# Key-row building for the last expert group: look-ahead depth, tile placement, and the schedule of the top-k lists of the second token group

A Trainium2 kernel in Tile, reviewed for correctness before it was run.

## The reference

~~~python
import math
import jax, jax.numpy as jnp
from jax import lax
import numpy as np
D_MODEL = 1024
BATCH = 1
SEQ = 512
DEPTH = 1
DEC_BATCH = 8
DEC_SEQ = 4
PAST_LEN = 4096
PAGE_SIZE = 128
MIX_WIDTH = D_MODEL
RET_WIDTH = MIX_WIDTH // 2
CONV_WIDTH = MIX_WIDTH - RET_WIDTH
RET_HEADS = 4
RET_DK = RET_WIDTH // RET_HEADS
RET_DV = RET_WIDTH // RET_HEADS
RET_CHUNK = 128
ROPE_BASE = 10000.0
CONV_K = 31
IN_WIDTH = 4 * RET_WIDTH + 2 * CONV_WIDTH
PEER_HEADS = 8
N_KEYS = 128
N_EXPERTS = N_KEYS * N_KEYS
PEER_DQ = 256
PEER_TOPK = 16
PEER_BLOCK = 128
ALPHA = (2.0 * DEPTH) ** 0.25
BETA = (8.0 * DEPTH) ** -0.25
LN_EPS = 1e-5
kernel_name = "hymba_retnet_conformer_peer_step"
def layer_norm(x, g, b):
    xf = x.astype(jnp.float32)
    mu = jnp.mean(xf, axis=-1, keepdims=True)
    var = jnp.mean(jnp.square(xf - mu), axis=-1, keepdims=True)
    y = (xf - mu) * lax.rsqrt(var + LN_EPS)
    return (y * g.astype(jnp.float32) + b.astype(jnp.float32)).astype(x.dtype)
def head_norm(x):
    xf = x.astype(jnp.float32)
    mu = jnp.mean(xf, axis=-1, keepdims=True)
    var = jnp.mean(jnp.square(xf - mu), axis=-1, keepdims=True)
    return ((xf - mu) * lax.rsqrt(var + LN_EPS)).astype(x.dtype)
def rope_tables(pos, dtype):
    inv_freq = ROPE_BASE ** (-jnp.arange(0, RET_DK, 2, dtype=jnp.float32) / RET_DK)
    ang = pos.astype(jnp.float32)[:, None] * inv_freq[None, :]
    return jnp.cos(ang)[:, None, :].astype(dtype), jnp.sin(ang)[:, None, :].astype(dtype)
def apply_rope(t, cos, sin):
    t1, t2 = t[..., : RET_DK // 2], t[..., RET_DK // 2:]
    return jnp.concatenate([t1 * cos - t2 * sin, t1 * sin + t2 * cos], axis=-1)
def retention(q, k, v, r0, log_gamma):
    b, t, h, _ = q.shape
    c = min(t, RET_CHUNK)
    n = t // c
    dt = q.dtype
    qc = q.reshape(b, n, c, h, RET_DK)
    kc = k.reshape(b, n, c, h, RET_DK)
    vc = v.reshape(b, n, c, h, RET_DV)
    i = jnp.arange(c, dtype=jnp.float32)
    rel = i[:, None] - i[None, :]
    lg = log_gamma[:, None, None]
    dmask = jnp.where(rel >= 0, jnp.exp(jnp.maximum(rel, 0.0) * lg), 0.0).astype(dt)
    decay_in = jnp.exp((i[None, :] + 1.0) * log_gamma[:, None]).astype(dt)
    decay_out = jnp.exp((c - 1.0 - i[None, :]) * log_gamma[:, None]).astype(dt)
    chunk_decay = jnp.exp(c * log_gamma)[:, None, None].astype(dt)
    scores = jnp.einsum('bnihd,bnjhd->bnhij', qc, kc) * dmask
    o_intra = jnp.einsum('bnhij,bnjhe->bnihe', scores, vc)
    kv = jnp.einsum('bnjhd,bnjhe,hj->bnhde', kc, vc, decay_out)
    def step(r, kv_n):
        return chunk_decay * r + kv_n, r
    r_final, r_prev = lax.scan(step, r0, jnp.moveaxis(kv, 1, 0))
    r_prev = jnp.moveaxis(r_prev, 0, 1)
    o_cross = jnp.einsum('bnihd,bnhde,hi->bnihe', qc, r_prev, decay_in)
    return (o_intra + o_cross).reshape(b, t, h, RET_DV), r_final
def conformer_conv(ca, cg, buf, dw_kernel, dw_bias, ln_g, ln_b):
    u = ca * jax.nn.sigmoid(cg)
    xpad = jnp.concatenate([buf, u], axis=1)
    y = lax.conv_general_dilated(
        xpad, dw_kernel[:, None, :], window_strides=(1,), padding='VALID',
        dimension_numbers=('NWC', 'WIO', 'NWC'), feature_group_count=CONV_WIDTH) + dw_bias
    y = jax.nn.silu(layer_norm(y, ln_g, ln_b))
    return y, xpad[:, -(CONV_K - 1):]
def peer(x2d, w_query, sub_keys_1, sub_keys_2, peer_u, peer_v):
    t = x2d.shape[0]
    nb = -(-t // PEER_BLOCK)
    xp = jnp.pad(x2d, ((0, nb * PEER_BLOCK - t), (0, 0))).reshape(nb, PEER_BLOCK, D_MODEL)
    def block(xb):
        q = (xb @ w_query).reshape(PEER_BLOCK, PEER_HEADS, PEER_DQ)
        q1, q2 = q[..., : PEER_DQ // 2], q[..., PEER_DQ // 2:]
        s1 = jnp.einsum('phd,hkd->phk', q1, sub_keys_1)
        s2 = jnp.einsum('phd,hkd->phk', q2, sub_keys_2)
        v1, i1 = lax.top_k(s1, PEER_TOPK)
        v2, i2 = lax.top_k(s2, PEER_TOPK)
        cand = (v1[..., :, None] + v2[..., None, :]).reshape(PEER_BLOCK, PEER_HEADS, PEER_TOPK * PEER_TOPK)
        sv, ci = lax.top_k(cand, PEER_TOPK)
        e1 = jnp.take_along_axis(i1, ci // PEER_TOPK, axis=-1)
        e2 = jnp.take_along_axis(i2, ci % PEER_TOPK, axis=-1)
        idx = e1 * N_KEYS + e2
        gate = jax.nn.softmax(sv.astype(jnp.float32), axis=-1).astype(xb.dtype)
        u = jnp.take(peer_u, idx, axis=0)
        act = jax.nn.gelu(jnp.einsum('phkd,pd->phk', u, xb), approximate=False)
        vv = jnp.take(peer_v, idx, axis=0)
        return jnp.einsum('phk,phkd->pd', gate * act, vv)
    out = lax.map(block, xp)
    return out.reshape(nb * PEER_BLOCK, D_MODEL)[:t]
def decoder_layer(x, r0, buf, cos, sin, log_gamma, w_in, b_in, dw_kernel, dw_bias,
                  conv_ln_g, conv_ln_b, w_out, ln1_g, ln1_b, w_query, sub_keys_1,
                  sub_keys_2, peer_u, peer_v, ln2_g, ln2_b):
    b, t, _ = x.shape
    proj = jnp.einsum('btd,de->bte', x, w_in) + b_in
    q, k, v, g, ca, cg = jnp.split(proj, 6, axis=-1)
    q = apply_rope(q.reshape(b, t, RET_HEADS, RET_DK), cos, sin)
    k = apply_rope(k.reshape(b, t, RET_HEADS, RET_DK), cos, sin) * (RET_DK ** -0.5)
    v = v.reshape(b, t, RET_HEADS, RET_DV)
    o, r_new = retention(q, k, v, r0, log_gamma)
    ret_out = jax.nn.silu(g) * head_norm(o).reshape(b, t, RET_WIDTH)
    conv_out, buf_new = conformer_conv(ca, cg, buf, dw_kernel, dw_bias, conv_ln_g, conv_ln_b)
    mix = jnp.einsum('bte,ed->btd', jnp.concatenate([ret_out, conv_out], axis=-1), w_out)
    x = layer_norm(ALPHA * x + mix, ln1_g, ln1_b)
    ffn = peer(x.reshape(b * t, D_MODEL), w_query, sub_keys_1, sub_keys_2, peer_u, peer_v)
    x = layer_norm(ALPHA * x + ffn.reshape(b, t, D_MODEL), ln2_g, ln2_b)
    return x, r_new, buf_new
def setup_inputs(seed: int = 0) -> dict:
    key = jax.random.key(seed)
    ks = jax.random.split(key, 24)
    def nrm(k, shape, scale):
        return jax.random.normal(k, shape, jnp.float32) * scale
    s_in = D_MODEL ** -0.5
    w_in = jnp.concatenate([
        nrm(ks[0], (DEPTH, D_MODEL, RET_WIDTH), s_in),
        nrm(ks[1], (DEPTH, D_MODEL, RET_WIDTH), s_in),
        nrm(ks[2], (DEPTH, D_MODEL, RET_WIDTH), s_in * BETA),
        nrm(ks[3], (DEPTH, D_MODEL, RET_WIDTH), s_in),
        nrm(ks[4], (DEPTH, D_MODEL, CONV_WIDTH), s_in),
        nrm(ks[5], (DEPTH, D_MODEL, CONV_WIDTH), s_in),
    ], axis=-1)
    return {
        "x_prompt": nrm(ks[6], (BATCH, SEQ, D_MODEL), 1.0),
        "x_sample": nrm(ks[7], (DEC_BATCH, DEC_SEQ, D_MODEL), 1.0),
        "state_retention": nrm(ks[8], (DEPTH, DEC_BATCH, RET_HEADS, RET_DK, RET_DV), 0.3),
        "cache_conv": nrm(ks[9], (DEPTH, DEC_BATCH, CONV_K - 1, CONV_WIDTH), 0.5),
        "w_in": w_in,
        "b_in": nrm(ks[10], (DEPTH, IN_WIDTH), 0.02),
        "dw_kernel": nrm(ks[11], (DEPTH, CONV_K, CONV_WIDTH), CONV_K ** -0.5),
        "dw_bias": nrm(ks[12], (DEPTH, CONV_WIDTH), 0.02),
        "conv_ln_g": 1.0 + nrm(ks[13], (DEPTH, CONV_WIDTH), 0.02),
        "conv_ln_b": nrm(ks[14], (DEPTH, CONV_WIDTH), 0.02),
        "w_out": nrm(ks[15], (DEPTH, MIX_WIDTH, D_MODEL), MIX_WIDTH ** -0.5 * BETA),
        "ln1_g": 1.0 + nrm(ks[16], (DEPTH, D_MODEL), 0.02),
        "ln1_b": nrm(ks[17], (DEPTH, D_MODEL), 0.02),
        "w_query": nrm(ks[18], (DEPTH, D_MODEL, PEER_HEADS * PEER_DQ), s_in),
        "sub_keys_1": nrm(ks[19], (DEPTH, PEER_HEADS, N_KEYS, PEER_DQ // 2), (PEER_DQ // 2) ** -0.5),
        "sub_keys_2": nrm(ks[20], (DEPTH, PEER_HEADS, N_KEYS, PEER_DQ // 2), (PEER_DQ // 2) ** -0.5),
        "peer_u": nrm(ks[21], (DEPTH, N_EXPERTS, D_MODEL), s_in),
        "peer_v": nrm(ks[22], (DEPTH, N_EXPERTS, D_MODEL), BETA * PEER_HEADS ** -0.5),
        "ln2_g": 1.0 + nrm(ks[23], (DEPTH, D_MODEL), 0.02),
        "ln2_b": nrm(jax.random.fold_in(key, 99), (DEPTH, D_MODEL), 0.02),
    }
def reference(x_prompt, x_sample, state_retention, cache_conv, w_in, b_in, dw_kernel,
              dw_bias, conv_ln_g, conv_ln_b, w_out, ln1_g, ln1_b, w_query, sub_keys_1,
              sub_keys_2, peer_u, peer_v, ln2_g, ln2_b):
    dt = x_prompt.dtype
    log_gamma = jnp.log(1.0 - 2.0 ** (-5.0 - jnp.arange(RET_HEADS, dtype=jnp.float32)))
    cos_p, sin_p = rope_tables(jnp.arange(x_prompt.shape[1]), dt)
    cos_s, sin_s = rope_tables(PAST_LEN + jnp.arange(x_sample.shape[1]), dt)
    bp = x_prompt.shape[0]
    yp, ys = x_prompt, x_sample
    ret_p, conv_p, ret_s, conv_s = [], [], [], []
    for l in range(DEPTH):
        params = (w_in[l], b_in[l], dw_kernel[l], dw_bias[l], conv_ln_g[l], conv_ln_b[l],
                  w_out[l], ln1_g[l], ln1_b[l], w_query[l], sub_keys_1[l], sub_keys_2[l],
                  peer_u[l], peer_v[l], ln2_g[l], ln2_b[l])
        r0 = jnp.zeros((bp, RET_HEADS, RET_DK, RET_DV), dt)
        buf0 = jnp.zeros((bp, CONV_K - 1, CONV_WIDTH), dt)
        yp, rp, cp = decoder_layer(yp, r0, buf0, cos_p, sin_p, log_gamma, *params)
        ys, rs, cs = decoder_layer(ys, state_retention[l], cache_conv[l], cos_s, sin_s, log_gamma, *params)
        ret_p.append(rp)
        conv_p.append(cp)
        ret_s.append(rs)
        conv_s.append(cs)
    return (yp, ys, jnp.stack(ret_p), jnp.stack(conv_p), jnp.stack(ret_s), jnp.stack(conv_s))
_drawn_inputs = setup_inputs
def setup_inputs(seed=0):
    import zlib
    import numpy as np
    out = dict(_drawn_inputs(seed))
    spreads = {}
    factors = {'dw_bias': 4.716,
     'conv_ln_g': 18.189,
     'conv_ln_b': 35.664,
     'ln2_g': 23.428,
     'ln2_b': 23.394}
    for name, (base, spread) in spreads.items():
        noise = np.random.default_rng([zlib.crc32(name.encode()), seed]).standard_normal(out[name].shape)
        drawn = base * np.exp(spread * noise) if base else spread * noise
        out[name] = __import__('jax').numpy.asarray(drawn.astype(out[name].dtype))
    for name, factor in factors.items():
        out[name] = (out[name] * factor).astype(out[name].dtype)
    return out
~~~

## The kernel before

This version passed the check below.

Parts that the change does not touch are left out, as marked.

~~~python
from contextlib import ExitStack
import numpy as np
import concourse.bass as bass
import concourse.tile as tile
from concourse import mybir
from concourse._compat import with_exitstack
F32 = mybir.dt.float32
F32R = mybir.dt.float32r
BF = mybir.dt.bfloat16
HF = mybir.dt.float16
I32 = mybir.dt.int32
U32 = mybir.dt.uint32
I16 = mybir.dt.int16
AF = mybir.ActivationFunctionType
OP = mybir.AluOpType
AX = mybir.AxisListType
PSUM = bass.MemoryType.PSUM
D = 1024
NP, NS = 512, 32
NT = NP + NS
SB, SQ = 8, 4
H, DH, C = 4, 128, 128
CW, CK = 512, 31
PH, NK, TK = 8, 128, 16
PAST = 4096
ALPHA = 2.0 ** 0.25
EPS = 1e-5
NR = NT - 128
NG2 = NS + 128
ND = NR - NG2
TB = 8
GS = 2.0 ** 13
KX = 48
K5 = 40
K4 = (56, 120)
UV = 4
FREE = 8
TB_AT = (31, 40, 56, 80)
SECOND = 34
TURN = (90, 92)
S_AT = 8
GATED = 116
EG = (32, 20, 44, 32)
E0S = (0, 32, 52, 96)
ROWS = [(a, TK // (a + 1)) for a in range(TK)]
NCAND = sum(n for _, n in ROWS)
def _consts():
    f = np.float32
    parts = {}
    pos = np.concatenate([np.arange(128), PAST + np.tile(np.arange(SQ), SB), np.arange(128, NP)]).astype(f)
    inv = (f(10000.0) ** (-np.arange(0, DH, 2, dtype=f) / f(DH))).astype(f)
    ang = (pos[None, :] * inv[:, None]).astype(f)
    cos, sin = np.cos(ang).astype(f), np.sin(ang).astype(f)
    parts["cos"] = np.concatenate([cos, cos], 0)
    parts["sin"] = np.concatenate([-sin, sin], 0)
    lg = np.log(1.0 - 2.0 ** (-5.0 - np.arange(H)))
    i = np.arange(C)
    mp = (i[:, None] <= i[None, :])[:, None, :] * (DH ** -0.5) * np.exp(-(i + 1.0)[:, None] * lg)[:, :, None]
    parts["mask_p"] = mp.reshape(128, -1)
    s = np.arange(NS)
    si, sb = s % SQ, s // SQ
    ms = ((sb[:, None] == sb[None, :]) & (si[:, None] <= si[None, :]))[:, None, :] * (DH ** -0.5)
    ms = ms * np.exp(-(si + 1.0)[:, None] * lg)[:, :, None]
    parts["mask_s"] = np.zeros((H, NS, H, NS))
    for h in range(H):
        parts["mask_s"][h, :, h] = ms[:, h]
    parts["mask_s"] = parts["mask_s"].reshape(128, -1)
    parts["kc_p"] = (DH ** -0.5) * np.exp((C - 1.0 - i)[:, None] * lg)
    parts["gq_p"] = np.exp((i + 1.0)[:, None] * lg)
    parts["gq2_p"] = np.exp(2 * (i + 1.0)[:, None] * lg)
    for n, v in (("kc_s", (DH ** -0.5) * np.exp((SQ - 1.0 - si)[:, None] * lg)),
                 ("gq_s", np.exp((si + 1.0)[:, None] * lg)), ("gq2_s", np.exp(2 * (si + 1.0)[:, None] * lg))):
        parts[n] = v.T.reshape(128, 1)
    parts["blk"] = np.tile((sb[:, None] == np.arange(SB)[None, :]) * 1.0, (H, 1))
    parts["ident"] = np.eye(128)
    parts["onesm"] = np.full((128, 128), 1.0 / CW)
    parts["eye32"] = np.tile(np.eye(32), (4, 1))
    late = ("ident",)
    off, arr = {}, []
    for part in (0, 1):
        names = [n for n in parts if (n in late) == bool(part)]
        cols = 0
        for n in names:
            off[n] = (part, cols, parts[n].shape[1])
            cols += parts[n].shape[1]
        arr.append(np.concatenate([parts[n].astype(f) for n in names], 1))
    return arr, off
(CONST, CONST2), COFF = _consts()
GAMMA = [1.0 - 2.0 ** (-5.0 - h) for h in range(H)]
@with_exitstack
def tile_step(ctx: ExitStack, tc: tile.TileContext, a, o):
    nc = tc.nc
    V, S, T, G = nc.vector, nc.scalar, nc.tensor, nc.gpsimd
    per = ctx.enter_context(tc.tile_pool(name="per", bufs=1))
    gp = ctx.enter_context(tc.tile_pool(name="gp", bufs=3))
    gw = ctx.enter_context(tc.tile_pool(name="gw", bufs=3))
    wps, right = ExitStack(), ExitStack()
    wp = wps.enter_context(tc.tile_pool(name="wp", bufs=4, side="right", reuse_waits="tile"))
    first = ExitStack()
    sel = [first.enter_context(tc.tile_pool(name="sel", bufs=2, side="right"))]
    scratch = [sel[0]]
    dr = ctx.enter_context(tc.tile_pool(name="dr", bufs=1, space=bass.MemoryType.DRAM))
    front = ExitStack()
    gx = front.enter_context(tc.tile_pool(name="gx", bufs=1, reuse_waits="tile"))
    fe = front.enter_context(tc.tile_pool(name="fe", bufs=1, reuse_waits="tile"))
    wk = front.enter_context(tc.tile_pool(name="wk", bufs=2, reuse_waits="tile"))
    ps = front.enter_context(tc.tile_pool(name="ps", bufs=5, space=PSUM, reuse_waits="tile"))
    ps0 = front.enter_context(tc.tile_pool(name="ps0", bufs=3, space=PSUM, reuse_waits="tile"))
# ... lines 109 to 111 left out
    def mmps():
        turn[0] += 1
        return banks[turn[0] % len(banks)].tile([128, 512], F32, name="mm")
    xt_v = a["xT"]
    lead2 = gp.tile([128, 2048], F32, name="g")
    xT0 = lead2[:, 0:8 * 160].rearrange("p (k t) -> p k t", k=8)
    cst = [fe.tile([128, CONST.shape[1]], F32, name="cst"), per.tile([128, CONST2.shape[1]], F32, name="cst2")]
# ... lines 119 to 121 left out
    cols = per.tile([128, 24 + 12 + 4 * CK], F32, name="cols")
# ... lines 123 to 125 left out
    def load_w(view, c0, places=(), after=None):
        ws = []
        for q in range(2):
            w = wp.tile([128, 8, 256], F32, name="w") if not places or places[q] is None else places[q]
            load = nc.sync.dma_start(w, view[c0 // 256 + q])
            if after is not None:
                behind(load, after)
            ws.append(w)
        return ws
    def load_win(blk):
        return load_w(a["w_in"], blk * 512)
    blk = fe.tile([128, 8 * (NR - NS) + 8 * NR], F32, name="blk")
# ... lines 138 to 146 left out
    def bc_row(name, src, n, pool=per, q=nc.scalar, after=None):
        t = pool.tile([128, n], F32, name=name)
        load = q.dma_start(t, bass.AP(tensor=src.tensor, offset=src.offset, ap=[[0, 128], [1, n]]))
        if after is not None:
            (await_ if q is nc.gpsimd else behind)(load, after)
        return t
    ln = []
    def shared():
        return per.tile([128, 2 * D], F32, name="ln")
# ... lines 156 to 164 left out
    def behind(ins, other):
        tc.add_manual_dep(ins.ins, other.ins.name, mybir.DependencyInfo(
            mybir.DependencyClass.NoSync, mybir.DependencyReason.DATA), reason="order")
    def await_(ins, other):
        tc.add_manual_dep(ins.ins, other.ins.name, mybir.DependencyInfo(
            mybir.DependencyClass.Sync, mybir.DependencyReason.DATA), reason="order")
    def small(name, shape, dt=F32, bufs=2):
        return wk.tile(shape, dt, name=name, bufs=bufs)
    iot = per.tile([128, NK, 2], HF, name="iot")
# ... lines 174 to 180 left out
    row = per.tile([128, NK], BF, name="row")
    G.iota(row, pattern=[[1, NK]], base=0, channel_multiplier=0, allow_small_or_imprecise_dtypes=True)
    unit_k = per.tile([128, 2], F32, name="unit_k")
    G.memset(unit_k[:, 0:1], 1.0)
    G.memset(unit_k[:, 1:2], float(NK))
    mhalf = per.tile([128, 1], F32, name="mhalf")
    G.memset(mhalf, -0.5)
    eps_c = per.tile([128, 1], F32, name="eps_c")
# ... lines 189 to 192 left out
    def pick(name, shape, dt=F32, bufs=2):
        return sel[0].tile(shape, dt, name=name, bufs=bufs if len(sel) < 2 else 1)
    u_p = fe.tile([128, 4, CK + NP], F32, name="u_p")
    G.memset(u_p[:, :, 0:CK - 1], 0.0)
    G.memset(u_p[:, :, CK - 1 + NP:], 0.0)
    dwt = fe.tile([128, 4, 4, 8], F32, name="dwt")
# ... lines 199 to 203 left out
    u_s = fe.tile([128, 4, SB, CK - 1 + SQ], F32, name="u_s")
    Rst = fe.tile([128, H, DH], F32, name="Rst")
# ... lines 206 to 214 left out
    def rope(w, blk, xT, n, col0, outs):
        for h in range(H):
            p = project(w, h, xT, 0, n)
            b = b_col[:, blk * 4 + h:blk * 4 + h + 1]
            B = small("ropeB", [128, 416], bufs=1)[:, :n]
            for to, of in ((slice(0, 64), slice(64, 128)), (slice(64, 128), slice(0, 64))):
                ins = S.activation(B[to], p[of], AF.Identity, bias=b[of])
            for c0, c1, dst in outs:
                V.scalar_tensor_tensor(dst[:, h], p[:, c0:c1], b, cc("cos")[:, col0 + c0:col0 + c1], op0=OP.add,
# ... lines 224 to 228 left out
    def glu(wcg, wca, xT, n, p0, s0=None, ms=range(4)):
        first = None
        for m in ms:
            p = project(wcg, m, xT, 0, n)
            sg = small("sg", [128, 416], bufs=1)
            ins = S.activation(sg[:, :n], p, AF.Sigmoid, bias=b_col[:, 20 + m:21 + m])
            first = first or ins
            p = project(wca, m, xT, 0, n)
            bca = b_col[:, 16 + m:17 + m]
            L = n if s0 is None else s0
            V.scalar_tensor_tensor(u_p[:, m, CK - 1 + p0:CK - 1 + p0 + L], p[:, 0:L], bca, sg[:, 0:L],
                                   op0=OP.add, op1=OP.mult)
            if s0 is not None:
                c = slice(s0, s0 + NS)
                V.scalar_tensor_tensor(u_s[:, m, :, CK - 1:], p[:, c].rearrange("p (b i) -> p b i", b=SB), bca,
                                       sg[:, c].rearrange("p (b i) -> p b i", b=SB), op0=OP.add, op1=OP.mult)
        return first
    def silu_gate(w, xT, n, outs, table):
        for m in range(4):
            p = project(w, m, xT, 0, n)
            b = b_col[:, 12 + m:13 + m]
            if table:
                for c0, c1, dst in outs:
                    S.activation(dst[:, m], p[:, c0:c1], AF.Silu, bias=b)
                continue
            sg = small("sg", [128, 416], bufs=1)
            S.activation(sg[:, :n], p, AF.Sigmoid, bias=b)
            for c0, c1, dst in outs:
                V.scalar_tensor_tensor(dst[:, m], p[:, c0:c1], b, sg[:, c0:c1], op0=OP.add, op1=OP.mult)
    def conv(y, L, p0):
        for m in range(4):
            S.activation(y[:, m], u_p[:, m, p0:p0 + L], AF.Identity, bias=dwb[:, m:m + 1], scale=dw[:, m, 0:1])
            for k in range(1, CK):
                V.scalar_tensor_tensor(y[:, m], u_p[:, m, p0 + k:p0 + k + L], dw[:, m, k:k + 1], y[:, m],
                                       op0=OP.mult, op1=OP.add)
    def tap_rows(m, L, p0, place):
        w = L + CK - 3
        rows = place[:, 0:4 * w].rearrange("p (g t) -> p g t", g=4)
        for g in range(4):
            for j in range(4):
                S.activation(rows[j * 32:j * 32 + 32, g], u_p[g * 32:g * 32 + 32, m, p0 + j:p0 + j + w], AF.Copy)
        taps = small("taps", [128, 32, 32], bufs=1)
        V.tensor_tensor(taps, cc("eye32").unsqueeze(1).to_broadcast([128, 32, 32]),
                        dwt[:, m].rearrange("p g k -> p (g k)").unsqueeze(2).to_broadcast([128, 32, 32]), op=OP.mult)
        return rows, taps.rearrange("p (g k) c -> p g k c", g=4)
    def conv_taps(y, m, L, rows, taps):
        p = mmps()
        for k in range(8):
            for g in range(4):
                T.matmul(p[g * 32:g * 32 + 32, :L], taps[:, g, k], rows[:, g, 4 * k:4 * k + L], start=(k == 0),
                         stop=(k == 7))
            if k % 2:
                yield
        S.activation(y[:, m], p[:, :L], AF.Identity, bias=dwb[:, m:m + 1])
    def conv_s(y, after):
        yp = y.rearrange("p m (b i) -> p m b i", b=SB)
# ... lines 285 to 293 left out
    def conv_norm(y, n):
# ... lines 295 to 303 left out
        rs = small("ropeB", [128, 416], bufs=1)
        S.activation(rs[:, :n], pv[:, :n], AF.Sqrt, bias=eps_c)
        V.reciprocal(rs[:, :n], rs[:, :n])
        for m in range(4):
            last = V.tensor_mul(y[:, m, :n], y[:, m, :n], rs[:, :n])
            S.activation(y[:, m, :n], y[:, m, :n], AF.Silu, bias=cg_b[:, m:m + 1], scale=cg_g[:, m:m + 1])
        return last
    bv = [None]
    def project_v(w, xT, c0, v=None):
# ... lines 313 to 316 left out
        if v is None:
            v = fe.tile([128, 512], F32, name="v", bufs=4)
        V.tensor_add(v, p, bv[0])
        return v
    def project_vs(w, xT, c0, after):
# ... lines 322 to 328 left out
        v = fe.tile([128, 512], F32, name="v", bufs=4)
# ... lines 330 to 333 left out
    def head_norm(po, kind, nh):
# ... lines 335 to 346 left out
        for h in range(nh):
            S.activation(on[:, h * DH:(h + 1) * DH], po[:, h * DH:(h + 1) * DH], AF.Identity, bias=nb[:, h:h + 1],
                         scale=rs[:, h:h + 1])
        return on
    def gate_heads(on, gT, c0):
# ... lines 352 to 355 left out
    def k_tokens(kT, c0):
# ... lines 357 to 360 left out
        for h in range(H):
            S.activation(kt[:, h * DH:(h + 1) * DH], pt[:, h * DH:(h + 1) * DH], AF.Copy, scale=cc("kc_p")[:, h:h + 1])
        return kt
    def scores(qT, kT, c0):
# ... lines 365 to 378 left out
    def advance(chunk, kt, v):
# ... lines 380 to 383 left out
        if chunk == 0:
            S.activation(Rst.rearrange("p h d -> p (h d)"), pk, AF.Copy)
        else:
            for h in range(H):
                V.scalar_tensor_tensor(Rst[:, h], Rst[:, h], float(GAMMA[h] ** C), pk[:, h * DH:(h + 1) * DH],
# ... lines 389 to 393 left out
    def retain_s(qT, kT, v, gT):
        n = NS
        flat = lambda t: t.rearrange("p h t -> p (h t)")
        rows = [slice(h * n, (h + 1) * n) for h in range(H)]
        pa = mmps()
        for h in range(H):
# ... lines 400 to 457 left out
    def layer_norm(t, n, g, b, src=None, table=False):
        st = gw.tile([128, 2, 6], F32, name="lst", bufs=3)
        mv = gw.tile([128, 2], F32, name="lmv", bufs=3)
# ... lines 461 to 464 left out
        rs = gw.tile([128, 1], F32, name="lrs", bufs=3)
# ... lines 466 to 518 left out
    def keys_or_scratch():
        return scratch[0].tile([128, 2 * D], F32, name="keys", bufs=1)
    keys = []
    def load_keys(q=nc.scalar, after=None, pool=None):
        room = pool.tile([128, 2 * D], F32, name="keys") if pool else keys_or_scratch()
# ... lines 524 to 534 left out
    def key_scores(heads, sb, p0=0):
# ... lines 536 to 541 left out
        S.activation(sb.rearrange("p s k -> p (s k)"), p[p0:p0 + len(heads) * w, :2 * NK], AF.Copy)
    def retrieve(score_of, hs, n, E, gate, e0, later=None):
        nh = len(hs)
        vf = pick("vf", [128, 2, nh, 2, TK])
# ... lines 546 to 592 left out
    def fresh(q_of):
        def score_of(h):
            sb = pick("score", [128, 2, NK])
            key_scores([(h, lambda s: q_of(h, s))], sb)
            return sb
# ... lines 598 to 601 left out
    def gather(x1, idx, gate, acc, slots):
        late = len(slots) == 128 and x1 is not x1_0
        for k in slots:
            if x1 is x1_0:
                pools = (gp, gp, gp, gx, per) if k < K5 else (gp, gp, gp, gx) if k < KX else (gp, gp, gp, per)
                if KX <= k < K4[0] or k >= K4[1]:
                    pools = (gp,)
            elif late:
                pools = (gp, gp, gp, per if k < FREE else gx2[0]) if k < 60 else (gp, gp, gp, gx2[0], bx)
            else:
                pools = (gp, gp, gp, per) if k < len(slots) - 4 else (gp,)
            pool = pools[k % len(pools)]
            t = shared() if pool is per else pool.tile([128, 2 * D], F32, name="g")
            at = step(k) if late and k >= FREE else -1
            while at >= len(marks):
                yield
            fetch = G.indirect_dma_start(out=t, out_offset=None, in_=a["uv"],
                                         in_offset=bass.IndirectOffsetOnAxis(ap=idx[:, k:k + 1], axis=0))
            if at >= 0:
                tc.add_manual_dep(fetch.ins, marks[at].ins.name, mybir.DependencyInfo(
                    mybir.DependencyClass.Sync, mybir.DependencyReason.DATA), reason="pace")
            act = gw.tile([128, 2], F32, name="act")
# ... lines 624 to 628 left out
            elif at >= 0:
                behind(dot, fence[0])
            if late and "rows" in steps:
                behind(dot, steps["rows"])
            dots.append(dot)
            wgt = gw.tile([128, 1], F32, name="wgt")
            gate_ = S.activation(act[:, 1:2], act[:, 0:1], AF.Gelu)
            if x1 is x1_0 and k >= GATED and "scores" in steps:
                behind(gate_, steps["scores"])
            S.activation(wgt, act[:, 1:2], AF.Copy, scale=gate[:, k:k + 1])
            v = t[:, D:]
            if k == slots[0]:
                S.activation(acc, v, AF.Copy, scale=wgt)
            else:
                V.scalar_tensor_tensor(acc, v, wgt, acc, op0=OP.mult, op1=OP.add)
            yield
# ... lines 645 to 651 left out
    def run(*gens):
        live = list(gens)
        while live:
            for g in list(live):
                for _ in range(g[1]):
# ... lines 657 to 659 left out
    x1_0 = per.tile([128, D], F32, name="x1_0")
    x1_dram = dr.tile([NG2, D], F32, name="x1_dram")
    E0 = per.tile([128, PH, TK], F32, name="E0")
    GT0 = per.tile([128, PH, TK], F32, name="GT0")
    I0 = per.tile([128, PH * TK], I32, name="I0")
    acc0 = per.tile([128, D], F32, name="acc")
    GSP = {"s": (32, 4), "b": (128, 1)}
    Eg, GTg, Ig = {}, {}, {}
    for g, (w_, r_) in GSP.items():
        Eg[g] = per.tile([128, PH // r_, TK], F32, name=f"E{g}")
        GTg[g] = per.tile([128, PH // r_, TK], F32, name=f"GT{g}")
        Ig[g] = per.tile([128, PH // r_ * TK], I32, name=f"I{g}")
    e1T = per.tile([128, ND], F32, name="e1T")
    e1H = per.tile([128, ND], HF, name="e1H")
    e2T = per.tile([128, ND], HF, name="e2T")
    gtT = per.tile([128, 2, ND], HF, name="gtT")
    n = NR
    lead = gp.tile([128, 4, 4, 128], F32, name="g")
# ... lines 678 to 681 left out
    samples = fe.tile([128, 4, 4, NS], F32, name="samples")
# ... lines 683 to 687 left out
    W0[2] = load_w(a["w_in"], 2 * 512, [t.rearrange("p (k e) -> p k e", k=8) for t in (
        gx.tile([128, 2 * D], F32, name="g"), per.tile([128, 8 * n], F32, name="x1T")[:, 0:2 * D])])
    gated = glu(W0[5], W0[4], xT0, 160, 0, 128)
    G.iota(iot, pattern=[[1, NK], [0, 2]], base=0, channel_multiplier=0, allow_small_or_imprecise_dtypes=True)
    bv[0] = bc_row("b_v", a["b_in"][:, 1024:1536], 512, fe, after=gated)
    for m in range(4):
# ... lines 694 to 709 left out
    x1T0 = gp.tile([128, 8, 128], F32, name="g")
    xr = fe.tile([128, D], F32, name="xr0")
# ... lines 712 to 717 left out
    scaled = per.tile([128, 128], F32, name="scaled")
    S.activation(scaled, ident, AF.Copy, scale=ALPHA)
    mix_norm(x1_0, 128, x1T0, 0, [x1_0[:, 0:512], x1_0[:, 512:]])
    g0_gates = GT0.rearrange("p h k -> p (h k)")
    advance(0, k_tokens(k0, 0), v0)
    states = fe.tile([128, D], F32, name="states")
    states6 = fe.tile([128, D], F32, name="xr0")
    for b, place in ((0, states), (6, states6)):
        behind(load_states(b, place.rearrange("p (b h e) -> p b h e", b=2, h=H)), lastk)
    xT = per.tile([128, 8, n], F32, name="x1T")
# ... lines 728 to 731 left out
    for h0 in range(0, PH, 2):
        w = load_w(a["w_query"], h0 * 256)
        qq = small("qe", [128, 4, 128], bufs=1)
        for hs in ([h0], [h0 + 1]) if h0 == 0 else ([h0, h0 + 1],):
            for h in hs:
                for s in range(2):
                    m = (h - h0) * 2 + s
                    S.activation(qq[:, m], project(w, m, x1T0, 0, 128), AF.Copy)
            retrieve(fresh(lambda h, s: qq[:, (h - h0) * 2 + s]), hs, 128, E0, GT0, hs[0],
                     led and (lambda ins: behind(ins, led[0])))
            ss = slice(hs[0] * TK, (hs[-1] + 1) * TK)
            c = V.tensor_copy(I0[:, ss], E0.rearrange("p h k -> p (h k)")[:, ss])
            led = led or [c]
    conv_s(yS, normed)
    now = tc.cur_priority
# ... lines 747 to 750 left out
    tc.cur_priority = now
    first.close()
    qp = ExitStack()
    qs0 = qp.enter_context(tc.tile_pool(name="qp", bufs=1, side="right", reuse_waits="tile")).tile([128, 4, n], F32, name="qs")
    scratch[0] = right.enter_context(tc.tile_pool(name="kp", bufs=1, side="right", reuse_waits="tile"))
# ... lines 756 to 763 left out
    def later_conv(y, L, p0):
        room = [blk[:, j * 2048:(j + 1) * 2048] for j in range(2)]
        rows = {}
        for m in range(4):
            glu(W0[5], wca, xT, L, p0, ms=[m])
            yield
            if m == 1:
                rows[0] = tap_rows(0, L, p0, room[0])
            if m == 2:
                yield from conv_taps(y, 0, L, *rows[0])
        w = load_win(2)
        for m in range(1, 4):
            rows[m] = tap_rows(m, L, p0, room[m % 2])
            vs.append(project_v(w, xT, 128 * (m - 1)))
            yield
            yield from conv_taps(y, m, L, *rows[m])
    banks[:] = [ps]
    r = slice(NS, n)
# ... lines 782 to 811 left out
    def mix_b(c0, m, after=None):
        mix_norm(xrs[c0], m, x1T, c0, pms[c0], after)
        if c0 < NG2:
            nc.sync.dma_start(x1_dram[c0:min(c0 + m, NG2)], xrs[c0][:min(m, NG2 - c0)])
    norm_rows("ln1")
    gate_heads(ons[1], gT, NS)
# ... lines 818 to 827 left out
    xrs[0], pms[0] = fe.tile([128, D], F32, name="xr0"), None
# ... lines 829 to 831 left out
    mix_a(NS + 2 * C, fe.tile([128, D], F32, name="states"))
# ... lines 833 to 851 left out
    uvp = ctx.enter_context(tc.tile_pool(name="uvp", bufs=UV, reuse_waits="tile"))
    gap = ctx.enter_context(tc.tile_pool(name="gap", bufs=1, reuse_waits="tile"))
    GW = {2: gap.tile([128, EG[2], ND], F32, name="Ga")}
    bx = ctx.enter_context(tc.tile_pool(name="bx", bufs=1, reuse_waits="tile"))
    bsel = ctx.enter_context(tc.tile_pool(name="bsel", bufs=1))
    left = ExitStack()
    rp = left.enter_context(tc.tile_pool(name="rp", bufs=1, reuse_waits="tile"))
    sel[0] = left.enter_context(tc.tile_pool(name="sel", bufs=2))
    rk = left.enter_context(tc.tile_pool(name="rk", bufs=1, reuse_waits="tile"))
    leftp = ExitStack()
    pq = leftp.enter_context(tc.tile_pool(name="pq", bufs=4, space=PSUM, reuse_waits="tile"))
    psp = [leftp.enter_context(tc.tile_pool(name="psp", bufs=4, space=PSUM, reuse_waits="tile"))]
    banks[:] = [pq]
    def places(e, ne):
        g = max(i for i in range(4) if E0S[i] <= e)
        return GW[g][:, e - E0S[g]:e - E0S[g] + ne]
    def place(e):
        return places(e, 1)[:, 0]
    def scores_of(e, ne=1):
        sp = psp[0].tile([128, 2, ND], F32, name="sp")
        for i in range(ne):
            u = uvp.tile([128, D], F32, name="uv").rearrange("p (k e) -> p k e", k=8)
            nc.sync.dma_start(u, a["ut"][e + i])
            for k in range(8):
                mm = T.matmul(sp[:, i], u[:, k], x1T[:, k, NG2:], start=(k == 0), stop=(k == 7), skip_group_check=True)
        return (sp[:, 0:ne] if ne > 1 else sp[:, 0]), mm
    eg = rp.tile([128, 4, PH, TK], F32, name="eg")
    sb = bx.tile([128, 2 * D], F32, name="g").rearrange("p (h s k) -> p h s k", h=PH, s=2)
    ss_ = bsel.tile([128, 2, 2, NK], F32, name="ss")
    qs = {}
    q_at = lambda c0, w: lambda h, s: qs[h // 2][:, h % 2 * 2 + s, c0:c0 + w]
    DG = ((0, 128), (128, ND - 128))
    qs1 = rk.tile([128, 4, n], F32, name="qs")
# ... lines 885 to 906 left out
    for g, (c0, m) in enumerate(DG):
        ef = eg[:m, g].rearrange("p h k -> p (h k)")
        ei = rp.tile([128, 128], I32, name="ei")[:m]
        V.tensor_copy(ei, ef)
        V.tensor_scalar(ei, ei, NK - 1, None, op0=OP.bitwise_and)
        e1 = rp.tile([128, 128], F32, name="e1", bufs=2)[:m]
        V.tensor_copy(e1, ei)
        e2 = ef
        V.tensor_sub(e2, ef, e1)
        V.tensor_scalar(e2, e2, 1.0 / NK, None, op0=OP.mult)
        p = mmps().rearrange("p (q t) -> p q t", q=4)
        for q, t in enumerate((e1, e2, eg[:m, 2 + g].rearrange("p h k -> p (h k)"))):
            mm = T.transpose(p[:, q, :m], t, ident[:m, :m])
            if q == 0:
                behind(mm, turned[g])
        gr = rp.tile([128, 128], F32, name="gr", bufs=2)[:, :m]
        S.activation(gr, p[:, 2, :m], AF.Copy, scale=GS)
        cs = slice(c0, c0 + m)
        S.activation(e1T[:, cs], p[:, 0, :m], AF.Copy, scale=-1.0)
        S.activation(e1H[:, cs], p[:, 0, :m], AF.Copy)
        S.activation(e2T[:, cs], p[:, 1, :m], AF.Copy)
        for q in range(2):
            V.tensor_copy(gtT[:, q, cs], gr)
            if q < 1:
                V.tensor_sub(gr, gr, gtT[:, q, cs])
    def topk_of(g, score_of, h0, nh, n, later=None):
        retrieve(score_of, range(h0, h0 + nh), n, Eg[g], GTg[g], h0, later)
        ss = slice(h0 * TK, (h0 + nh) * TK)
        V.tensor_copy(Ig[g][:, ss], Eg[g].rearrange("p h k -> p (h k)")[:, ss])
    w_, r_ = GSP["s"]
    keys_done = early_keys(TURN[1], E0S[3])
    gbs = ExitStack()
    gb = gbs.enter_context(tc.tile_pool(name="gb", bufs=1, side="right", reuse_waits="tile"))
    GW[0] = gb.tile([128, EG[0], ND], F32, name="Gb")
    left.close()
    leftp.close()
    psp[:] = [ctx.enter_context(tc.tile_pool(name="psc", bufs=2, space=PSUM, reuse_waits="tile"))]
    pbs = ExitStack()
    pdn = [pbs.enter_context(tc.tile_pool(name="pbd", bufs=3, space=PSUM, reuse_waits="tile"))]
    sel[:] = [bsel, True]
    dw_ = ctx.enter_context(tc.tile_pool(name="dw_", bufs=3, reuse_waits="tile"))
    gc = ctx.enter_context(tc.tile_pool(name="gc", bufs=1, reuse_waits="tile"))
    GW[1] = gc.tile([128, EG[1], ND], F32, name="Gc")
    def pairs_of(x, t1):
        return x[:, t1:t1 + TB].rearrange("p (a b) -> p a b", b=2).unsqueeze(2)
    def build(bt, e0, ne, nt, ahead=False):
        def rows(t1):
            A = bt.tile([128, TB * NK], HF, name="A", bufs=2 if ahead else 3)
            if t1 // TB % 2:
                A = A.rearrange("p (a k b) -> p a k b", b=2, k=NK)
                V.tensor_tensor(A, iot.unsqueeze(1).to_broadcast([128, TB // 2, NK, 2]),
                                pairs_of(e1H, t1).to_broadcast([128, TB // 2, NK, 2]), op=OP.is_equal)
                A = [A[:, t // 2, :, t % 2] for t in range(TB)]
            else:
                A = A.rearrange("p (t k) -> p t k", t=TB)
                for t in range(TB):
                    S.activation(A[:, t], row, AF.Abs, bias=e1T[:, t1 + t:t1 + t + 1])
                S.activation(A, A, AF.Relu, bias=1.0, scale=-1.0)
                A = [A[:, t] for t in range(TB)]
            M = bt.tile([128, TB // 2, ne, 2], HF, name="M", bufs=1)
            V.tensor_tensor(M, iot[:, e0:e0 + ne].unsqueeze(1).to_broadcast([128, TB // 2, ne, 2]),
                            pairs_of(e2T, t1).to_broadcast([128, TB // 2, ne, 2]), op=OP.is_equal)
            B = bt.tile([128, 2, TB // 2, ne, 2], HF, name="B")
            for q in range(2):
                made = V.tensor_tensor(B[:, q], M, pairs_of(gtT[:, q], t1).to_broadcast([128, TB // 2, ne, 2]), op=OP.mult)
            if ahead and t1 < nt:
                steps["rows"] = made
            return A, B
        unit, gate, ready = max(nt, TB), [], []
        for u in range(0, ND, unit):
            while len(ready) * TB < u + unit:
                ready.append(rows(len(ready) * TB))
            if ahead and u == 0:
                gate.append((yield))
            for t in range(u, u + unit):
                if t % nt == 0:
                    bank = pdn[0].tile([128, nt, ne if ahead else 128], F32, name="mm")
                    pt = bank[:, :, :ne]
                    if t == 0 and not ahead:
                        keep_busy(24, bank.rearrange("p t e -> p (t e)"), keys_done)
                A, B = ready[t // TB]
                for q in range(2):
                    mm = T.matmul(pt[:, t % nt], A[t % TB], B[:, q, t % TB // 2, :, t % 2], start=(q == 0),
                                  stop=(q == 1))
                    if t == q == 0 and gate:
                        behind(mm, gate[0])
                if t % nt == nt - 1:
                    while ahead and len(ready) * TB < min(ND, u + 2 * unit):
                        ready.append(rows(len(ready) * TB))
                    yield pt, slice(t - nt + 1, t + 1), mm
    def s_stage(e, n=ND):
        (sp, mm), G_ = scores_of(e), place(e)
        W = dw_.tile([128, ND], F32, name="W")
        S.activation(W[:, :n], sp[:, :n], AF.Gelu)
        if n < ND:
            S.activation(G_[:, n:], sp[:, n:], AF.Gelu)
        V.tensor_mul(G_[:, :n], G_[:, :n], W[:, :n])
        return mm
    def first_keys():
        with tc.tile_pool(name="bt", bufs=2, reuse_waits="tile") as bt:
            done, units = 0, ND // TB
            for pt, ts, mm in build(bt, 0, E0S[3], TB):
                part = lambda e0, e1: pt[:, :, e0:e1].rearrange("p t e -> p e t")
                to = lambda e0, e1: places(e0, e1 - e0)[:, :, ts]
                cuts = sorted({0, done, EG[0], E0S[2], E0S[3]})
                for e0, e1 in zip(cuts, cuts[1:]):
                    if e0 < done or e0 >= E0S[2]:
                        last = V.scalar_tensor_tensor(to(e0, e1), part(e0, e1), 1.0 / GS, to(e0, e1), op0=OP.mult,
                                                      op1=OP.mult)
                    else:
                        S.activation(to(e0, e1), part(e0, e1), AF.Copy, scale=1.0 / GS)
                while done < E0S[2] * (ts.stop // TB) // units:
                    s_stage(done, ts.stop)
                    done += 1
# ... lines 1021 to 1023 left out
    def last_keys():
        with tc.tile_pool(name="bt", bufs=2, reuse_waits="tile") as bt:
            b = build(bt, E0S[3], EG[3], 16, True)
            next(b)
            got = b.send((yield))
            while got:
                pt, ts, _ = got
                S.activation(GW[3][:, :, ts], pt.rearrange("p t e -> p e t"), AF.Copy, scale=1.0 / GS)
                yield
                got = next(b, None)
    def v_row(e):
        vt = uvp.tile([128, D], F32, name="uv")
        nc.sync.dma_start(vt, a["uv"][e * NK:(e + 1) * NK, D:])
        return vt
    def v_products(e, vt, b, qs=(0, 1)):
        W = place(e)
        return [T.matmul(pB[b][q], W[:, b * 128:(b + 1) * 128], vt[:, q * 512:(q + 1) * 512], start=False,
                         stop=(e == NK - 1), skip_group_check=True) for q in qs]
    def v_stage(e):
        vt = v_row(e)
        for b in range(2):
            mm = v_products(e, vt, b)[-1]
        marks.append(mm)
    def phases():
        b = last_keys()
# ... lines 1049 to 1054 left out
        gd = ctx.enter_context(tc.tile_pool(name="gd", bufs=1, side="right", reuse_waits="tile"))
        GW[3] = gd.tile([128, EG[3], ND], F32, name="Gd")
        more = iter(range(E0S[3], NK))
        for e in range(E0S[1], E0S[3]):
            v_stage(e)
            if SECOND <= e < SECOND + ND // 8:
                if (e - SECOND) % 2 == 0:
                    b.send(marks[-1] if e == SECOND else None)
            elif e >= SECOND:
                marks.append(s_stage(next(more)))
            yield
        for _ in b:
            pass
        for e in more:
            marks.append(s_stage(e))
        for e in range(E0S[3], NK - UV):
            v_stage(e)
            yield
        ends = [(e, v_row(e)) for e in range(NK - UV, NK)]
        last = None
        for b, qs in ((0, (0, 1)), (1, (0,)), (1, (1,))):
            for e, vt in ends:
                ps_ = v_products(e, vt, b, qs)
                if last is not None:
                    for p in ps_:
                        behind(p, last)
                if e % 2 and not (b and e < NK - 1):
                    marks.append(ps_[-1])
                yield
            last = ps_[-1]
    def step(k):
        return k * 19 // 16
    def lists_b(i):
        if i not in listed:
            last = dots[-1]
            listed.append(i)
            topk_of("b", lambda h: sb[:, h], i * 2, 2, 128, lambda ins: behind(ins, last))
    def fetched():
        def room():
            return gp.tile([128, 2 * D], F32, name="g")[:, :D]
# ... lines 1095 to 1097 left out
        x1s = per.tile([128, D], F32, name="x1_0")
        for b in range(r_):
            nc.scalar.dma_start(x1s[b * w_:(b + 1) * w_], x1_dram[0:w_])
        ac = per.tile([128, D], F32, name="acc")
        for k, _ in enumerate(gather(x1s, Ig["s"], GTg["s"].rearrange("p h k -> p (h k)"), ac, range(PH // r_ * TK))):
            if k in TB_AT:
                lists_b(TB_AT.index(k))
            yield
        norm_rows("ln2")
# ... lines 1107 to 1112 left out
        x1b = per.tile([128, D], F32, name="x1_0")
        nc.scalar.dma_start(x1b, x1_dram[NS:NG2])
        ac = per.tile([128, D], F32, name="acc")
        for k, _ in enumerate(gather(x1b, Ig["b"], GTg["b"].rearrange("p h k -> p (h k)"), ac, range(128))):
            if len(dots) - 128 in TB_AT:
                lists_b(TB_AT.index(len(dots) - 128))
            if len(dots) - 128 == 60:
                norm_rows("ln2")
            yield
        finish(x1b, [ac[:, 0:512], ac[:, 512:]], 128, [(0, 128, o[0][0, 128:256])], room(), True, nc.scalar)
        yield
    for _ in gather0:
        pass
    fence.append(first_keys())
    pbs.close()
    pdn[0] = ctx.enter_context(tc.tile_pool(name="pdn", bufs=2, space=PSUM, reuse_waits="tile"))
    pacc = ctx.enter_context(tc.tile_pool(name="pacc", bufs=1, space=PSUM, reuse_waits="tile"))
    pB = [[pacc.tile([128, 512], F32, name=f"pB{b}{q}") for q in range(2)] for b in range(2)]
# ... lines 1131 to 1133 left out
    gx2.append(ctx.enter_context(tc.tile_pool(name="gx2", bufs=1, reuse_waits="tile")))
    run((phases(), 1), (fetched(), 1))
    for b in range(2):
        t = gp.tile([128, 2 * D], F32, name="g")[:, :D]
# ... lines 1138 to 1141 left out
_OUTS = [((1, 512, 1024), 'float32'), ((8, 4, 1024), 'float32'), ((1, 1, 4, 128, 128), 'float32'),
         ((1, 1, 30, 512), 'float32'), ((1, 8, 4, 128, 128), 'float32'), ((1, 8, 30, 512), 'float32')]
def layouts(inputs):
# ... lines 1145 to 1152 left out
    arr = {
# ... lines 1154 to 1157 left out
        "cache_conv": i["cache_conv"], "cacheT": i["cache_conv"][0].transpose(2, 0, 1),
        "ut": i["peer_u"][0].reshape(NK, NK, 8, 128).transpose(1, 3, 2, 0),
        "uv": np.concatenate([i["peer_u"][0], i["peer_v"][0]], 1).reshape(NK, NK, 2 * D).transpose(1, 0, 2).reshape(NK * NK, -1),
    }
    return {k: np.ascontiguousarray(v) for k, v in arr.items()}
def kernel(**inputs):
# ... lines 1164 to 1167 left out
    for name, v in layouts(inputs).items():
        arrays[f"in_{name}_dram"] = v
        args[name] = nc.dram_tensor(f"in_{name}_dram", v.shape, mybir.dt.from_np(v.dtype), kind="ExternalInput").ap()
    outs = []
    for n, (shape, dtype) in enumerate(_OUTS):
        dt = mybir.dt.from_np(np.dtype(dtype))
        outs.append(nc.dram_tensor(f"out_{n}_dram", shape, dt, kind="ExternalOutput").ap())
    with tile.TileContext(nc, schedule_with_timeline_sim=True) as tc:
        tile_step(tc, args, outs)
    r = _run(nc, [arrays], core_ids=[0])
    return tuple(r.results[0][f"out_{n}_dram"] for n in range(len(_OUTS)))
~~~

## The change

While the last group of expert keys is built beside the V products, the one-hot key rows `A` should be ready one block earlier, so that the tensor engine does not wait for them. Row building is split into `keys_of`, which makes `A`, and `rows`, which makes `M` and `B` and keeps `A` one block ahead. The third `A` buffer costs no new SBUF: every third block takes the `ss` slot of `bsel`, whose score tile has the same byte size. The two later top-k lists move to slots 48 and 88 to suit the new load on the vector engine.

~~~diff
--- before.py
+++ after.py
@@ -34,9 +34,9 @@
 K5 = 40
 K4 = (56, 120)
 UV = 4
 FREE = 8
-TB_AT = (31, 40, 56, 80)
+TB_AT = (31, 40, 48, 88)
 SECOND = 34
 TURN = (90, 92)
 S_AT = 8
 GATED = 116
@@ -949,31 +949,36 @@
     GW[1] = gc.tile([128, EG[1], ND], F32, name="Gc")
     def pairs_of(x, t1):
         return x[:, t1:t1 + TB].rearrange("p (a b) -> p a b", b=2).unsqueeze(2)
     def build(bt, e0, ne, nt, ahead=False):
-        def rows(t1):
-            A = bt.tile([128, TB * NK], HF, name="A", bufs=2 if ahead else 3)
+        def keys_of(t1):
+            if ahead and t1 // TB % 3 == 2:
+                A = bsel.tile([128, TB * NK], HF, name="ss")
+            else:
+                A = bt.tile([128, TB * NK], HF, name="A", bufs=2 if ahead else 3)
             if t1 // TB % 2:
                 A = A.rearrange("p (a k b) -> p a k b", b=2, k=NK)
                 V.tensor_tensor(A, iot.unsqueeze(1).to_broadcast([128, TB // 2, NK, 2]),
                                 pairs_of(e1H, t1).to_broadcast([128, TB // 2, NK, 2]), op=OP.is_equal)
-                A = [A[:, t // 2, :, t % 2] for t in range(TB)]
-            else:
-                A = A.rearrange("p (t k) -> p t k", t=TB)
-                for t in range(TB):
-                    S.activation(A[:, t], row, AF.Abs, bias=e1T[:, t1 + t:t1 + t + 1])
-                S.activation(A, A, AF.Relu, bias=1.0, scale=-1.0)
-                A = [A[:, t] for t in range(TB)]
+                return [A[:, t // 2, :, t % 2] for t in range(TB)]
+            A = A.rearrange("p (t k) -> p t k", t=TB)
+            for t in range(TB):
+                S.activation(A[:, t], row, AF.Abs, bias=e1T[:, t1 + t:t1 + t + 1])
+            S.activation(A, A, AF.Relu, bias=1.0, scale=-1.0)
+            return [A[:, t] for t in range(TB)]
+        def rows(t1):
+            while ahead and len(first) * TB < min(ND, t1 + 2 * TB) or len(first) * TB <= t1:
+                first.append(keys_of(len(first) * TB))
             M = bt.tile([128, TB // 2, ne, 2], HF, name="M", bufs=1)
             V.tensor_tensor(M, iot[:, e0:e0 + ne].unsqueeze(1).to_broadcast([128, TB // 2, ne, 2]),
                             pairs_of(e2T, t1).to_broadcast([128, TB // 2, ne, 2]), op=OP.is_equal)
             B = bt.tile([128, 2, TB // 2, ne, 2], HF, name="B")
             for q in range(2):
                 made = V.tensor_tensor(B[:, q], M, pairs_of(gtT[:, q], t1).to_broadcast([128, TB // 2, ne, 2]), op=OP.mult)
             if ahead and t1 < nt:
                 steps["rows"] = made
-            return A, B
-        unit, gate, ready = max(nt, TB), [], []
+            return first[t1 // TB], B
+        unit, gate, first, ready = max(nt, TB), [], [], []
         for u in range(0, ND, unit):
             while len(ready) * TB < u + unit:
                 ready.append(rows(len(ready) * TB))
             if ahead and u == 0:
~~~

## The check

The check is the build for the chip, then a run in the instruction-level simulator with its race detector on. The run must end, and the outputs must be finite and agree with the reference within bounds. The ways it can end:

A. it passes
B. a data race: two accesses to the same memory (SBUF, PSUM or DRAM) that nothing orders, a PSUM bank conflict among them
C. a semaphore race: a wait that different increments can meet, or an increment or clear that is not ordered with a wait and can change what the wait sees
D. deadlock or hang: instructions wait on each other for ever, whether the build finds the cycle, the simulator stops, or the run times out
E. NaN or inf turns up in an output or on the way
F. wrong values: finite, but they differ from the reference by more than the check allows
G. a read of memory that was never written or still holds another tile's data, or an access out of bounds
H. the build refuses the kernel: no space, an operand or instruction that the hardware rules do not allow, or a check of the builder such as low-precision accumulation
I. the chip stops the program with an error

## The review, before the run

**Slot `ss` of `bsel` (least trusted).** The pool has `bufs=1`. `ss_` is `[128, 2, 2, NK]` F32, which is 2048 bytes per partition. The new tile is `[128, TB * NK]` HF, also 2048 bytes, so the slot does not grow.

The danger is a read of `ss_` traced after `keys_of(16)` takes the slot. Its readers are the top-k of group `s`, and that call is in left-out lines. Group `s` is gathered at the start of `fetched()`. The unused-looking `S_AT = 8` beside `TB_AT` fits the left-out tail of the `first_keys` loop over 32 units.

`fence.append(first_keys())` is traced before `run((phases(), 1), (fetched(), 1))`, so the tile would be dead by then. The lists traced later read `sb[:, h]`, not `ss_`. `retrieve` is likely not using a tag `ss` of its own, because it already ran on `bsel` while `ss_` was live. This point is inferred, not seen.

**Rotation of `A` when `ahead`.** `ND` = 256, so there are 32 blocks; `nt` = 16, so there are two blocks per unit.
- At the start, `rows(0)` makes blocks 0 and 1, and `rows(8)` makes block 2. These take two `bt` slots and `ss`.
- After unit s, whose matmuls have read blocks 2s and 2s+1, the refill calls `rows` for blocks 2s+2 and 2s+3. Those calls make key blocks 2s+3 and 2s+4.
- Block j replaces block j−3 in its slot: 3 over 0, 4 over 1, 5 over 2, 6 over 3. The replaced blocks are 2s and 2s+1, whose matmuls are already traced.
- Live blocks are at most three in a row, so at most one has `t1 // TB % 3 == 2`.

No tile is read after its slot passes on. No writer waits for a matmul that comes later in the code, so there is no slot cycle.

**Bounds of the new loop.** `ahead and X or Y` groups as intended. `rows(248)` stops at 32 blocks through `min(ND, ...)`. Without `ahead`, only `len(first) * TB <= t1` counts, so `first_keys` makes one block per call with `bufs=3`, as before.

**Name `first`.** It is assigned in `build`, so the closure in `rows` reads the list there. The outer `ExitStack` of that name is untouched.

**`M` and `B`.** Their buffers and trace positions relative to the matmuls are unchanged. `B` has two buffers, and both old blocks have been consumed before the refill. `steps["rows"]` is still set by the first two blocks.

**Writers of `A`.** Each block is written by one engine: ScalarE on even blocks, VectorE on odd. Every byte is written before TensorE reads it. Tile orders the slot change from the accessors. `ss` alternates parity (2, 5, 8), which only changes which engine waits.

**`TB_AT`.** After slot k of group `b`, `len(dots) - 128` is 33 + k (128 from the first group, 32 from `s`).
- 31 fires at the end of `s`, giving list 0 before slot 0.
- 40 fires at k = 7, giving list 1, needed from slot 32.
- 48 fires at k = 15, giving list 2, needed from slot 64.
- 88 fires at k = 55, giving list 3, needed from slot 96.

Extra pacing yields can repeat a value, but `if i not in listed` guards that.

**`sb` in `bx`.** The late gather takes `bx` only for `k >= 60` with k % 5 == 4, first at k = 64. The last read of `sb` is list 3, traced after slot 55. That leaves nine slots, so the later value is still safe.

**Ordering edges.** `behind(ins, last)` and the `marks` dependency still point from earlier to later traced instructions, so they close no cycle.

**PSUM and numerics.** Banks, start and stop flags, and evacuations are unchanged. The same values are computed in the same accumulation order. Dtypes and shapes of operands are the same, and the HF views start on element boundaries.

Chances: A 0.88, B 0.02, C 0.01, D 0.03, E 0.005, F 0.015, G 0.025, H 0.014, I 0.001.

Forecast: A

## The result

The version passed the check.

## An earlier try

An earlier version of this change deadlocked:

~~~text
DeadlockException: Deadlock detected!
Tile g_10317 (needed by I-10320, InstDMACopy from kernel.py::618) is waiting for a slot of tag 'g' (without tag= or offset=, a tile's tag is its name) of pool 'bx' (bufs=1); all of that tag's slots are held by g_3253.
Tile g_10474 (needed by I-10477, InstDMACopy from kernel.py::618) is waiting for a slot of tag 'g' (without tag= or offset=, a tile's tag is its name) of pool 'gp' (bufs=3); all of that tag's slots are held by g_10333, g_10349, g_10365.
Tile g_10522 (needed by I-10525, InstDMACopy from kernel.py::618) is waiting for a slot of tag 'g' (without tag= or offset=, a tile's tag is its name) of pool 'gx2' (bufs=1); all of that tag's slots are held by g_10442.
If the tiles on a line above must be live at the same time, raise bufs= for their tag or give some of them another tag.
  line 1178, in kernel: with tile.TileContext(nc, schedule_with_timeline_sim=True) as tc:
~~~

From that version to this one:

~~~diff
--- before.py
+++ after.py
@@ -29,19 +29,19 @@
 NG2 = NS + 128
 ND = NR - NG2
 TB = 8
 GS = 2.0 ** 13
 KX = 48
 K5 = 40
 K4 = (56, 120)
 UV = 4
 FREE = 8
-TB_AT = (31, 40, 80, 100)
+TB_AT = (31, 40, 48, 88)
 SECOND = 34
 TURN = (90, 92)
 S_AT = 8
 GATED = 116
 EG = (32, 20, 44, 32)
 E0S = (0, 32, 52, 96)
 ROWS = [(a, TK // (a + 1)) for a in range(TK)]
 NCAND = sum(n for _, n in ROWS)
 def _consts():
@@ -944,63 +944,65 @@
     pbs = ExitStack()
     pdn = [pbs.enter_context(tc.tile_pool(name="pbd", bufs=3, space=PSUM, reuse_waits="tile"))]
     sel[:] = [bsel, True]
     dw_ = ctx.enter_context(tc.tile_pool(name="dw_", bufs=3, reuse_waits="tile"))
     gc = ctx.enter_context(tc.tile_pool(name="gc", bufs=1, reuse_waits="tile"))
     GW[1] = gc.tile([128, EG[1], ND], F32, name="Gc")
     def pairs_of(x, t1):
         return x[:, t1:t1 + TB].rearrange("p (a b) -> p a b", b=2).unsqueeze(2)
     def build(bt, e0, ne, nt, ahead=False):
-        def rows(t1):
+        def keys_of(t1):
             if ahead and t1 // TB % 3 == 2:
                 A = bsel.tile([128, TB * NK], HF, name="ss")
             else:
                 A = bt.tile([128, TB * NK], HF, name="A", bufs=2 if ahead else 3)
             if t1 // TB % 2:
                 A = A.rearrange("p (a k b) -> p a k b", b=2, k=NK)
                 V.tensor_tensor(A, iot.unsqueeze(1).to_broadcast([128, TB // 2, NK, 2]),
                                 pairs_of(e1H, t1).to_broadcast([128, TB // 2, NK, 2]), op=OP.is_equal)
-                A = [A[:, t // 2, :, t % 2] for t in range(TB)]
-            else:
-                A = A.rearrange("p (t k) -> p t k", t=TB)
-                for t in range(TB):
-                    S.activation(A[:, t], row, AF.Abs, bias=e1T[:, t1 + t:t1 + t + 1])
-                S.activation(A, A, AF.Relu, bias=1.0, scale=-1.0)
-                A = [A[:, t] for t in range(TB)]
+                return [A[:, t // 2, :, t % 2] for t in range(TB)]
+            A = A.rearrange("p (t k) -> p t k", t=TB)
+            for t in range(TB):
+                S.activation(A[:, t], row, AF.Abs, bias=e1T[:, t1 + t:t1 + t + 1])
+            S.activation(A, A, AF.Relu, bias=1.0, scale=-1.0)
+            return [A[:, t] for t in range(TB)]
+        def rows(t1):
+            while ahead and len(first) * TB < min(ND, t1 + 2 * TB) or len(first) * TB <= t1:
+                first.append(keys_of(len(first) * TB))
             M = bt.tile([128, TB // 2, ne, 2], HF, name="M", bufs=1)
             V.tensor_tensor(M, iot[:, e0:e0 + ne].unsqueeze(1).to_broadcast([128, TB // 2, ne, 2]),
                             pairs_of(e2T, t1).to_broadcast([128, TB // 2, ne, 2]), op=OP.is_equal)
             B = bt.tile([128, 2, TB // 2, ne, 2], HF, name="B")
             for q in range(2):
                 made = V.tensor_tensor(B[:, q], M, pairs_of(gtT[:, q], t1).to_broadcast([128, TB // 2, ne, 2]), op=OP.mult)
             if ahead and t1 < nt:
                 steps["rows"] = made
-            return A, B
-        unit, gate, ready = max(nt, TB), [], []
+            return first[t1 // TB], B
+        unit, gate, first, ready = max(nt, TB), [], [], []
         for u in range(0, ND, unit):
-            while len(ready) * TB < min(ND, u + unit + (TB if ahead else 0)):
+            while len(ready) * TB < u + unit:
                 ready.append(rows(len(ready) * TB))
             if ahead and u == 0:
                 gate.append((yield))
             for t in range(u, u + unit):
                 if t % nt == 0:
                     bank = pdn[0].tile([128, nt, ne if ahead else 128], F32, name="mm")
                     pt = bank[:, :, :ne]
                     if t == 0 and not ahead:
                         keep_busy(24, bank.rearrange("p t e -> p (t e)"), keys_done)
                 A, B = ready[t // TB]
                 for q in range(2):
                     mm = T.matmul(pt[:, t % nt], A[t % TB], B[:, q, t % TB // 2, :, t % 2], start=(q == 0),
                                   stop=(q == 1))
                     if t == q == 0 and gate:
                         behind(mm, gate[0])
                 if t % nt == nt - 1:
-                    while ahead and len(ready) * TB < min(ND, u + 2 * unit + TB):
+                    while ahead and len(ready) * TB < min(ND, u + 2 * unit):
                         ready.append(rows(len(ready) * TB))
                     yield pt, slice(t - nt + 1, t + 1), mm
     def s_stage(e, n=ND):
         (sp, mm), G_ = scores_of(e), place(e)
         W = dw_.tile([128, ND], F32, name="W")
         S.activation(W[:, :n], sp[:, :n], AF.Gelu)
         if n < ND:
             S.activation(G_[:, n:], sp[:, n:], AF.Gelu)
         V.tensor_mul(G_[:, :n], G_[:, :n], W[:, :n])
~~~

## Which parts matter

Each of these was run through the same check:

- the change without its part at lines 38 to 38 (from `TB_AT = (31, 40, 56, 80)`) of the kernel before: passed the check

## Why

**The late gather and `sb`.** The tool message of the earlier try points to this place. `sb` takes the one slot of tag `g` in `bx`. The lists of group `b` read it through `lambda h: sb[:, h]`. The late gather uses the same slot, under `else (gp, gp, gp, gx2[0], bx)`, first at k = 64.

After slot k of group `b`, `len(dots) - 128` is 33 + k. The entry 88 therefore puts the last list after slot 55. It is ordered behind `last = dots[-1]`, which is dot 55. Dot 55 needs nothing from `bx`, so `sb` can be released before slot 64 wants the room.

In the earlier try the last entry was 100, so the list came after slot 67. In code order, `sb` is made first, the fetch of slot 64 comes next, and the last reader of `sb` follows slot 67. The fetch waits for `sb` to be released. That needs the last list, which is held behind dot 67.

Dot 67 needs an `act` tile, and that tag has three buffers and is first written in code order. So dot 67 comes after dot 64, which needs the fetch of slot 64. The circle closes.

The tool numbers agree:
- `g_10317` waits on `bx`, held by `g_3253`, so it is the first late user, k = 64.
- `g_10333`, `g_10349` and `g_10365` follow at steps of 16, which makes them k = 65, 66 and 67 in `gp`.
- The next is `g_10442` in `gx2`, k = 68. That step is 77 instead of 16, so a block of other instructions lies between, where the list stands.
- `g_10474` is then k = 70 and `g_10522` is k = 73. They wait on tiles whose release hangs on the `acc` chain through slot 64.

By this count 96 is the largest last entry that keeps the last list ahead of slot 64 in code order. With 97, the list would stand behind dot 64 itself (not run).

**Rotation of `A`.** `first.append(keys_of(len(first) * TB))` runs one block ahead of `B`. The start makes blocks 0, 1 and 2. The refill after unit s makes blocks 2s+3 and 2s+4, as far as block 31, in the slots of 2s and 2s+1, whose matmuls already stand earlier in the code. Two `bt` slots and `ss` hold exactly three live blocks.

**Rotation of `B`.** `while ahead and len(ready) * TB < min(ND, u + 2 * unit)` keeps two `B` blocks live in two buffers. The earlier try asked for a third before the matmuls of block 0. That third writer had to wait for them. No visible line makes those matmuls wait for it, and the report does not name tag `B`. The new split takes the look-ahead from `A` alone.

**The slot `ss`.** Both tiles are 2048 bytes per partition, so the slot does not grow. The first `keys_of` for the last group is traced after `first_keys()`. The readers of `ss_` are in left-out lines; the passing run shows they were no obstacle.

**What the runs decide.** With `TB_AT` left at (31, 40, 56, 80), the key-row part passed, so it stands without the new schedule. In that run the last list follows slot 47, also before slot 64.

**Not settled.** The earlier try differs from this version in both `TB_AT` and the look-ahead of `B`, and no run separates them. The tile names point to `TB_AT`. The exact instruction inside `retrieve` that receives `later`, and the form of `dot`, are in left-out lines.

## On a chip

No run on a chip is shown, so whether the extra block of look-ahead saves time there is open. The Trainium skill's SBUF page says a VectorE instruction with two SBUF inputs contends with a GpSimd instruction that reads SBUF. It also reports a probe in which `tensor_tensor`, the VectorE operation of the row building, did not stall a DMA, so the real pace of row building beside the gathers is open too. No new correctness hazard on silicon is visible in the code of the change.

## The review in hindsight

The forecast A was right. Two steps decided it. One was the count "block j replaces block j−3 in its slot", with the replaced matmuls already traced. The other was the check of `bx`: "first at k = 64", against the last list after slot 55. That second check is exactly the condition the earlier try broke.

One argument was too weak: "still point from earlier to later traced instructions, so they close no cycle". In the earlier try these edges also pointed forward, from dot 67 to the list, and by the account above still took part in the deadlock. A wait for a slot makes an instruction depend on the last reader of the holder, and that reader can stand later in the code. That the edges point forward does not settle the matter until the slot waits are checked, as the paragraph on `sb` did for `bx`.

The review gave the least trust to `ss`, whose readers are left out. That was fair, but by the account above the value of `TB_AT` was the place where a small change could break the build: 88 leaves nine slots, and by the count 97 leaves none.

## What to carry to other kernels

When a change moves the point where work is issued, find the last reader of every tile whose slot a later loop reuses, and count the trip at which the reuse begins. Where the last reader stands after that trip in code order, check whether it waits, directly or through other instructions, for work of that trip. Ordering edges that all point forward do not rule out a deadlock, because a slot wait can make an instruction depend on a reader that stands later. When deepening a look-ahead, count the live blocks of each tag separately.
